# A change to a kernel

A Trainium2 kernel in Tile for eight cores. Each change is traced through the code before it is run; then its result is given, and at the end why.

## The inputs

From the reference program:

~~~python
D_MODEL = 2048
BATCH = 1
SEQ = 256
DEPTH = 2
MIX_WIDTH = D_MODEL
MLSTM_WIDTH = MIX_WIDTH // 2
MLSTM_HEADS = 4
MLSTM_DV = MLSTM_WIDTH // MLSTM_HEADS
MLSTM_DK = MLSTM_DV // 2
MLSTM_CHUNK = 64
POOL_WIDTH = MIX_WIDTH - MLSTM_WIDTH
POOL_WINDOWS = (2, 4, 8, 16)
POOL_GROUP = POOL_WIDTH // len(POOL_WINDOWS)
EVEN_SIZES = (MLSTM_HEADS * MLSTM_DK, MLSTM_HEADS * MLSTM_DK, MLSTM_WIDTH, MLSTM_WIDTH, MLSTM_HEADS, MLSTM_HEADS, POOL_WIDTH)
EVEN_IN = sum(EVEN_SIZES)
GLA_HEADS = 4
GLA_DK_TOTAL = D_MODEL // 2
GLA_DV_TOTAL = D_MODEL
GLA_DK = GLA_DK_TOTAL // GLA_HEADS
GLA_DV = GLA_DV_TOTAL // GLA_HEADS
GLA_GATE_RANK = 16
GLA_TAU = 16.0
GLA_CHUNK = 32
ODD_SIZES = (GLA_DK_TOTAL, GLA_DK_TOTAL, GLA_DV_TOTAL, GLA_DV_TOTAL, GLA_GATE_RANK)
ODD_IN = sum(ODD_SIZES)
PEER_KEYS = 128
PEER_EXPERTS = PEER_KEYS * PEER_KEYS
PEER_HEADS = 8
PEER_QDIM = 256
PEER_HALF = PEER_QDIM // 2
PEER_TOPK = 16
PEER_BLOCK = 128
N_EVEN = (DEPTH + 1) // 2
N_ODD = DEPTH // 2
def setup_float32(seed: int = 0) -> dict:
    key = jax.random.key(0)
    ks = jax.random.split(key, 21)
    f32 = jnp.float32
    def nrm(k, shape, std):
        return jax.random.normal(k, shape, f32) * std
    def gain(k, shape):
        return 1.0 + 0.02 * jax.random.normal(k, shape, f32)
    return {
        'x': jax.random.normal(ks[0], (BATCH, SEQ, D_MODEL), f32),
        'e_norm': gain(ks[1], (N_EVEN, D_MODEL)),
        'e_w_in': nrm(ks[2], (N_EVEN, D_MODEL, EVEN_IN), D_MODEL ** -0.5),
        'e_b_igate': nrm(ks[3], (N_EVEN, MLSTM_HEADS), 0.1),
        'e_b_fgate': 3.0 + nrm(ks[4], (N_EVEN, MLSTM_HEADS), 0.5),
        'e_head_gain': gain(ks[5], (N_EVEN, MLSTM_WIDTH)),
        'e_w_pool': nrm(ks[6], (N_EVEN, len(POOL_WINDOWS), POOL_GROUP, POOL_GROUP), POOL_GROUP ** -0.5),
        'e_pool_scale': gain(ks[7], (N_EVEN, POOL_WIDTH)),
        'e_w_out': nrm(ks[8], (N_EVEN, MIX_WIDTH, D_MODEL), MIX_WIDTH ** -0.5),
        'o_norm': gain(ks[9], (N_ODD, D_MODEL)),
        'o_w_in': nrm(ks[10], (N_ODD, D_MODEL, ODD_IN), D_MODEL ** -0.5),
        'o_w_gate': nrm(ks[11], (N_ODD, GLA_GATE_RANK, GLA_DK_TOTAL), GLA_GATE_RANK ** -0.5),
        'o_b_gate': nrm(ks[12], (N_ODD, GLA_DK_TOTAL), 0.1),
        'o_head_gain': gain(ks[13], (N_ODD, GLA_DV_TOTAL)),
        'o_w_out': nrm(ks[14], (N_ODD, GLA_DV_TOTAL, D_MODEL), GLA_DV_TOTAL ** -0.5),
        'f_norm': gain(ks[15], (DEPTH, D_MODEL)),
        'f_w_q': nrm(ks[16], (DEPTH, D_MODEL, PEER_HEADS * PEER_QDIM), D_MODEL ** -0.5),
        'f_sub_keys': nrm(ks[17], (DEPTH, PEER_HEADS, 2, PEER_KEYS, PEER_HALF), PEER_HALF ** -0.5),
        'f_u': nrm(ks[18], (DEPTH, PEER_EXPERTS, D_MODEL), D_MODEL ** -0.5),
        'f_v': nrm(ks[19], (DEPTH, PEER_EXPERTS, D_MODEL), PEER_HEADS ** -0.5),
        'final_norm': gain(ks[20], (D_MODEL,)),
    }
def setup_float32(seed=0):
    import zlib
    import numpy as np
    out = dict(_drawn_inputs(seed))
    spreads = {}
    factors = {'e_b_igate': 200.0, 'o_head_gain': 28.488, 'final_norm': 23.652}
    for name, (base, spread) in spreads.items():
        noise = np.random.default_rng([zlib.crc32(name.encode()), seed]).standard_normal(out[name].shape)
        drawn = base * np.exp(spread * noise) if base else spread * noise
        out[name] = jnp.asarray(drawn.astype(out[name].dtype))
    for name, factor in factors.items():
        out[name] = (out[name] * factor).astype(out[name].dtype)
    return out
def setup_inputs():
    return {k: jnp.asarray(v).astype(jnp.bfloat16) for k, v in setup_float32(0).items()}
~~~

## The kernel

This version passes the check below. Parts that the changes do not touch are left out, as marked.

~~~python
import numpy as np
import ml_dtypes
from contextlib import ExitStack
import concourse.bass as bass
import concourse.tile as tile
from concourse import mybir
from concourse.kernels.custom_comms.mesh import (
    tile_mesh_allgather_device,
    tile_mesh_alltoall_device,
)
F32 = mybir.dt.float32
BF = mybir.dt.bfloat16
HF = mybir.dt.float16
I32 = mybir.dt.int32
U8 = mybir.dt.uint8
ALU = mybir.AluOpType
AF = mybir.ActivationFunctionType
AX = mybir.AxisListType
RG = [list(range(8))]
EPS = 1e-6
CA, CB, HB = "core_a", "core_b", "hbm"
ALL = (CA, CB, HB)
HD = (CA, CB)
# ... lines 24 to 43 left out
def bc(ap, axis, n):
    a = ap.unsqueeze(axis)
    shape = list(a.shape)
    shape[axis] = n
    return a.broadcast_to(shape)
def kernel(tc, ins, outs):
    nc = tc.nc
    V, S, G, T = nc.vector, nc.scalar, nc.gpsimd, nc.tensor
    pid = nc.partition_id()
    hd = pid // 2
    hf = pid % 2
    es = ExitStack()
    def inl(name, arr, dt=np.float32):
        return nc.inline_tensor(np.ascontiguousarray(arr).astype(dt), name=name)
    with es:
        const = es.enter_context(tc.tile_pool(name="const", bufs=1))
        sm = es.enter_context(tc.tile_pool(name="sm", bufs=1))
        act = es.enter_context(tc.tile_pool(name="act", bufs=5))
        wb = es.enter_context(tc.tile_pool(name="wb", bufs=7))
        utp = es.enter_context(tc.tile_pool(name="utp", bufs=11))
        rawp = es.enter_context(tc.tile_pool(name="rawp", bufs=4))
        wk = es.enter_context(tc.tile_pool(name="wk", bufs=2))
        PS = bass.MemoryType.PSUM
        acc = es.enter_context(tc.tile_pool(name="acc", bufs=4, space=PS))
        tpp = es.enter_context(tc.tile_pool(name="tpp", bufs=2, space=PS))
        ms = es.enter_context(tc.tile_pool(name="ms", bufs=2, space=PS))
        def acc_t(dt=F32):
            return acc.tile([128, 512 if dt == F32 else 1024], dt, tag="acc", name="acc")
        def tp_t(dt=BF):
            return tpp.tile([128, 1024], dt, tag="tp", name="tp")
        def ms_t(dt=F32):
            return ms.tile([128, 512 if dt == F32 else 1024], dt, tag="ms", name="ms")
        t2p = es.enter_context(tc.tile_pool(name="t2p", bufs=6))
        xcp = es.enter_context(tc.tile_pool(name="xcp", bufs=2))
        class Carve:
            def __init__(self, name):
                self.t = act_t(name)
                self.o = 0
            def __call__(self, shape, dt):
                n = 1
                for d in shape[1:]:
# ... lines 85 to 96 left out
        def t2_t(name, shape):
            t = t2p.tile([128, 512], F32, tag="t2", name=name)
            n = 1
            for d in shape[1:]:
                n *= d
            a = t[: shape[0], :n]
            if len(shape) == 3:
                a = a.rearrange("p (a b) -> p a b", a=shape[1])
            if len(shape) == 4:
                a = a.rearrange("p (a b c) -> p a b c", a=shape[1], b=shape[2])
            return a
        def act_t(name):
            return act.tile([128, 4128], BF, tag="act", name=name)
        S.preload_act_table_set("natural_log_exp_and_others")
        def ln_set():
            tc.keep_in_program_order(S.preload_act_table_set("natural_log_exp_and_others"))
        def w8_t(name, cols):
            return wb.tile([128, 4096], BF, tag="wb", name=name)[:, : 16 * cols].rearrange("p (k c) -> p k c", k=16)
        bf16 = ml_dtypes.bfloat16
        eye = np.eye(128, dtype=np.float32)
        identb = const.tile([128, 128], BF, name="identb")
        identh = const.tile([128, 128], HF, name="identh")
        identf = const.tile([128, 128], F32, name="identf")
        onesf = const.tile([128, 128], F32, name="onesf")
        onesb = const.tile([128, 8], BF, name="onesb")
        eps_t = const.tile([128, 1], F32, name="eps_t")
        one_t = const.tile([128, 1], F32, name="one_t")
        iotab = const.tile([128, 16], BF, name="iotab")
        iotaw = const.tile([128, 128, 8], BF, name="iotaw")
        iota7 = const.tile([128, 128], I32, name="iota7")
        iota8 = const.tile([128, 256], I32, name="iota8")
        maskneg = const.tile([128, 256], F32, name="maskneg")
        mask64 = const.tile([128, 128], U8, name="mask64")
        bpool = const.tile([128, 2, 256], BF, name="bpool")
        sel = const.tile([128, 16], F32, name="sel")
# ... lines 132 to 136 left out
        e_g = const.tile([128, 16], BF, name="e_g")
# ... lines 138 to 151 left out
        wpool = const.tile([128, 2, 128], BF, name="wpool")
# ... lines 153 to 155 left out
        ones256 = const.tile([128, 256], F32, name="ones256")
# ... lines 157 to 164 left out
        bif = const.tile([128, 2], BF, name="bif")
# ... lines 166 to 181 left out
        colb = const.tile([128, 14], BF, name="colb")
        colf = const.tile([128, 14], F32, name="colf")
        ncol = [0]
        def col_load(ap1d, n):
            o = ncol[0]
            ncol[0] += n
            G.dma_start(colb[:, o : o + n], ap1d.rearrange("(n p) -> p n", p=128))
            return colf[:, o : o + n]
        gain_e = col_load(ins["e_head_gain"][0], 1)
        pscale = col_load(ins["e_pool_scale"][0], 1)
        g_f0 = col_load(ins["f_norm"][0], 2)
        g_f1 = col_load(ins["f_norm"][1], 2)
        g_o = col_load(ins["o_norm"][0], 2)
# ... lines 195 to 198 left out
        wgate_b = const.tile([16, 256], BF, name="wgate_b")
        wgate = const.tile([16, 256], F32, name="wgate")
        G.dma_start(wgate_b[:], ins["o_w_gate"][0])
        G.tensor_copy(wgate[:], wgate_b[:])
        G.dma_start(iotab[:], inl("c_iotab", np.tile(np.arange(16), (128, 1)), bf16)[:])
        G.dma_start(iotaw[:], inl("c_iotaw", np.tile(np.repeat(np.arange(128), 8).reshape(1, 128, 8), (128, 1, 1)), bf16)[:])
        G.dma_start(iota7[:], inl("c_iota7", np.tile(np.arange(128), (128, 1)), np.int32)[:])
        G.dma_start(iota8[:], inl("c_iota8", np.tile(ar, (128, 1)), np.int32)[:])
# ... lines 207 to 209 left out
        def rsqrt_cols(dst, src, n):
            lt = wk.tile([128, src.shape[1]], F32, tag="lnt%d" % src.shape[1], name="lnt")
            S.activation(lt[:], src, AF.Ln, bias=eps_t[:], scale=1.0 / n)
            S.activation(dst, lt[:], AF.Exp, scale=-0.5)
        def row_bcast(rs, dt, name):
            ps = ms_t()
            for j in range(2):
                dg = wk.tile([128, 128], F32, tag="dg", name="dg")
                V.tensor_scalar(dg[:], identf[:], rs[:, j : j + 1], None, ALU.mult)
                T.matmul(ps[:, j * 128 : j * 128 + 128], onesf[:], dg[:], start=True, stop=True)
            rb = sm.tile([128, 256], dt, tag="rb%d" % (dt == F32), name=name + "_rb")
            S.copy(rb[:], ps[:, :256])
            return rb
        class UT:
            def __init__(self, L):
                self.ud = ins["f_u"][L].rearrange("(b p) d -> p b d", p=128)
                self.n = 0
                self.raw = {}
                self.uts = []
            def load(self, b):
                if b < 16 and b not in self.raw:
                    self.raw[b] = rawp.tile([128, 2048], BF, tag="raw", name="raw")
                    nc.sync.dma_start(self.raw[b][:], self.ud[:, b, :])
            def fill(self, n, eng="VS"):
                for _ in range(n):
                    if self.n >= 32:
                        return
                    b, q = divmod(self.n, 2)
                    if q == 0:
                        self.load(b)
                        self.uts.append(utp.tile([128, 16, 128], BF, tag="ut", name="ut"))
                    raw, ut = self.raw[b], self.uts[b]
                    tp = tp_t()
                    for kk in range(8):
                        k = q * 8 + kk
                        ins_ = T.transpose(tp[:, kk * 128 : kk * 128 + 128], raw[:, k * 128 : k * 128 + 128], identb[:])
                        if kk == 0:
                            tc.keep_in_program_order(ins_)
                    dst = ut[:, q * 8 : q * 8 + 8, :].rearrange("p k e -> p (k e)")
                    if eng[self.n % len(eng)] == "S":
                        S.copy(dst, tp[:])
                    else:
                        V.tensor_copy(dst, tp[:])
                    self.n += 1
                    if q == 1:
                        self.load(b + 4)
        def peer_w(L):
            wq = w8_t("p%dwq" % L, 256)
            nc.sync.dma_start(wq, ins["f_w_q"][L].rearrange("(k p) f -> p k f", p=128))
            kb = sm.tile([128, 2, 128], BF, tag="kb", name="kb")
            nc.sync.dma_start(kb[:], ins["f_sub_keys"][L, 0].rearrange("s n c -> n s c"))
            return wq, kb
        def peer_k(pw):
            wq, kb = pw
            kT = sm.tile([128, 2, 128], F32, tag="kT", name="kT")
            tp = ms_t(BF)
            for p in range(2):
                i_ = T.transpose(tp[:, p * 128 : p * 128 + 128], kb[:, p, :], identb[:])
                if p == 0:
                    tc.keep_in_program_order(i_)
            V.tensor_copy(kT[:], tp[:, :256].rearrange("p (s n) -> p s n", s=2))
            return wq, kT
        ut0 = UT(0)
        ut1 = UT(1)
        hT = act_t("hT")[:, :4096].bitcast(HF).rearrange("p (k t) -> p k t", k=16)
        for k4 in range(4):
            tp = tp_t()
# ... lines 277 to 286 left out
        ssx = sm.tile([128, 2], F32, name="ssx")
        junkx = rawp.tile([128, 2048], BF, tag="raw", name="junkx")
        for j in range(2):
            S.activation(junkx[:], xsb[:, j, :], AF.Square, accum_out=ssx[:, j : j + 1])
        junk = sm.tile([128, 512], BF, name="junk")
        rsx = sm.tile([128, 2], F32, name="rsx")
        rsqrt_cols(rsx[:], ssx[:], 2048)
        nrsx = sm.tile([128, 2], F32, name="nrsx")
        V.tensor_scalar(nrsx[:], rsx[:], -1.0, None, ALU.mult)
        rbx = row_bcast(rsx, F32, "x")
        def out_w(wsrc, name):
            wo = w8_t(name, 256)
            nc.sync.dma_start(wo, wsrc)
            return wo
        wo_e = out_w(ins["e_w_out"][0].rearrange("(k p) f -> p k f", p=128), "eo_w")
        pw0 = peer_w(0)
        for b in range(4):
            ut0.load(b)
        ec = Carve("ec")
        sig = ec([128, 2, 128], F32)
        gif = sm.tile([128, 4], F32, name="gif")
        gj = sm.tile([128, 8], F32, name="gj")
        zBs = []
        for j in range(2):
# ... lines 311 to 314 left out
            V.scalar_tensor_tensor(gj[:], zB[:, 128:136], rsx[:, j : j + 1], sel[:, 8:16], ALU.mult, ALU.mult, accum_out=gif[:, 2 + j : 3 + j])
            V.tensor_scalar(sig[:, j, :], zB[:, 0:128], nrsx[:, j : j + 1], 44.0, ALU.mult, ALU.min)
        V.tensor_scalar(gif[:, 0:2], gif[:, 0:2], bif[:, 0:1], None, ALU.add)
        V.tensor_scalar(gif[:, 2:4], gif[:, 2:4], bif[:, 1:2], None, ALU.add)
        xres = xcp.tile([128, 2, 256], F32, tag="xc", name="xres")
        vaug = ec([128, 2, 257], HF)
        V.memset(vaug[:, :, 256:257], 1.0)
        pin = ec([128, 2, 256], HF)
        qkT = ec([128, 2, 256], HF)
        def even_qk():
            for m in range(2):
                ps = acc_t()
                for k in range(16):
                    T.matmul(ps[:, :256], wqk[:, k, m * 128 : m * 128 + 128], hT[:, k, :], start=k == 0, stop=k == 15)
                V.scalar_tensor_tensor(qkT[:, m, :], ps[:, :256], 1.0 if m == 0 else 128.0**-0.5, rbx[:], ALU.mult, ALU.mult)
        def even_v():
            for j in range(2):
                zA = acc_t()
                for k in range(16):
                    T.matmul(zA[:, :256], hT[:, k, j * 128 : j * 128 + 128], wzv[:, k, :], start=k == 0, stop=k == 15)
                S.activation(vaug[:, j, 0:256], zA[:, 0:256], AF.Copy, scale=rsx[:, j : j + 1])
        def even_p():
            for j in range(2):
                zA = acc_t()
                for k in range(16):
                    T.matmul(zA[:, :256], hT[:, k, j * 128 : j * 128 + 128], wzp[:, k, :], start=k == 0, stop=k == 15)
                V.tensor_scalar(pin[:, j, :], zA[:, 0:256], rsx[:, j : j + 1], None, ALU.mult)
# ... lines 342 to 351 left out
        S.activation(lg, ab, AF.Exp, scale=-1.0)
        S.activation(lg, lg, AF.Ln, bias=one_t[0:1, :])
        V.scalar_tensor_tensor(lf, fr, 0.0, lg, ALU.min, ALU.subtract)
        V.tensor_tensor_scan(br, ones256[0:1, :], lf, 0.0, ALU.mult, ALU.add)
        V.tensor_tensor(ar_, ir, br, ALU.subtract)
        V.tensor_tensor_scan(Mr, ones256[0:1, :], ar_, 0.0, ALU.mult, ALU.max)
        V.tensor_tensor(em, br, Mr, ALU.add)
        S.activation(em, em, AF.Exp, scale=-1.0)
        cps = ms_t()
        for j in range(2):
            T.matmul(cps[:, j : j + 1], ar_[:, j * 128 : j * 128 + 128], one_t[0:1, :], start=True, stop=True)
            T.matmul(cps[:, 2 + j : 3 + j], em[:, j * 128 : j * 128 + 128], one_t[0:1, :], start=True, stop=True)
        cols = sm.tile([128, 4], F32, name="cols")
        V.tensor_copy(cols[:], cps[:, 0:4])
        mps = ms_t()
        T.matmul(mps[:, 0:256], onesf[0:1, :], Mr, start=True, stop=True)
        negM = ec([128, 256], F32)
        S.activation(negM, mps[:, 0:256], AF.Copy, scale=-1.0)
        S.activation(sig, sig, AF.Exp)
        S.activation(sig, sig, AF.Ln, bias=one_t[:])
        S.activation(sig, sig, AF.Exp, scale=-1.0)
        even_v()
        ut0.fill(2)
        SD = []
        for s in range(2):
            n = 256 - 128 * s
            dm = ec([128, n], F32)
            V.scalar_tensor_tensor(dm, negM[:, 128 * s :], cols[:, s : s + 1], maskneg[:, :n], ALU.add, ALU.min)
            S.activation(dm, dm, AF.Exp)
            ps = acc_t()
            T.matmul(ps[:, :n], qkT[:, 1, s * 128 : s * 128 + 128], qkT[:, 0, s * 128 :], start=True, stop=True)
            sd = wk.tile([128, n], HF, tag="sd%d" % s, name="sd")
            V.tensor_tensor(sd[:], ps[:, :n], dm, ALU.mult)
            SD.append(sd)
        even_p()
        ut0.fill(2)
        ybuf = sm.tile([128, 516], BF, tag="pay", name="ybuf")[:, :512].bitcast(HF)
        hm = ec([128, 2, 128], HF)
        st = sm.tile([128, 2, 4], F32, name="st")
        for j in range(2):
            ps = acc_t()
            T.matmul(ps[:, :257], SD[0][:, j * 128 : j * 128 + 128], vaug[:, 0, :], start=True, stop=j == 0)
            if j:
                T.matmul(ps[:, :257], SD[1][:], vaug[:, 1, :], start=False, stop=True)
            V.tensor_scalar(st[:, j, 0:1], ps[:, 256:257], cols[:, 2 + j : 3 + j], None, ALU.max)
            V.tensor_scalar(st[:, j, 1:2], ps[:, 256:257], -1.0, None, ALU.mult)
            V.tensor_tensor(st[:, j, 0:1], st[:, j, 0:1], st[:, j, 1:2], ALU.max)
# ... lines 399 to 402 left out
            V.scalar_tensor_tensor(hm[:, j, :], ps[:, 0:128], st[:, j, 3:4], sig[:, j, :], ALU.mult, ALU.mult)
        tp = ms_t(HF)
        for j in range(2):
            T.transpose(tp[:, j * 128 : j * 128 + 128], hm[:, j, :], identh[:])
        V.tensor_scalar(ybuf[:, 0:256], tp[:, 0:256], gain_e[:, 0:1], None, ALU.mult)
        mixT = ec([128, 2, 256], HF)
        for ct in range(2):
            ps = acc_t()
            for j in range(2):
                T.matmul(ps[:, :256], pin[:, j, ct * 128 : ct * 128 + 128], bpool[:, j, :], start=j == 0, stop=j == 1)
            V.tensor_copy(mixT[:, ct, :], ps[:, :256])
        ps = acc_t()
# ... lines 415 to 419 left out
            for j in range(2):
                T.transpose(tp[:, i * 256 + j * 128 : i * 256 + j * 128 + 128], xs[:, j, i * 128 : i * 128 + 128], identb[:])
        S.copy(xres[:], tp[:, :512].rearrange("p (i t) -> p i t", i=2))
        ut0.fill(2)
        def gather(dst, src):
            tile_mesh_allgather_device(tc, dst, src, "R p f -> S p R f", replica_groups=RG)
        def out_proj(yall, wo, xold, name):
            xnew = xcp.tile([128, 2, 256], F32, tag="xc", name=name + "_x")
            for i in range(2):
                ps = acc_t()
                n = 0
                for (sl, off, kt) in yall:
                    T.matmul(ps[:, :256], wo[:, kt, i * 128 : i * 128 + 128], sl[:, off : off + 256], start=n == 0, stop=n == 15)
                    n += 1
                V.tensor_tensor(xnew[:, i, :], ps[:, :256], xold[:, i, :], ALU.add)
            return xnew
        def norm_gather(x, gcol, name, dt, fills):
            pay = sm.tile([128, 516], dt, tag="pay", name=name + "_pay")
            sq = sm.tile([128, 2, 256], BF, tag="sq", name=name + "_sq")
            for i in range(2):
                V.tensor_scalar(pay[:, i * 256 : i * 256 + 256], x[:, i, :], gcol[:, i : i + 1], None, ALU.mult)
                S.activation(sq[:, i, :], x[:, i, :], AF.Square)
            ps = ms_t()
            for j in range(2):
                for i in range(2):
                    T.matmul(ps[:, j : j + 1], sq[:, i, j * 128 : j * 128 + 128], onesb[:, 0:1], start=i == 0, stop=i == 1)
            V.tensor_copy(pay[:, 512:516].bitcast(F32), ps[:, 0:2])
            al = act_t(name + "_all").bitcast(dt).rearrange("p (c f) -> p c f", c=8)
            gather(al.bitcast(F32), pay[:].bitcast(F32))
            fills()
            ss = sm.tile([128, 2], F32, tag="ss", name=name + "_ss")
            V.tensor_reduce(ss[:], al[:, :, 512:516].bitcast(F32).rearrange("p c j -> p j c"), AX.X, ALU.add)
            rs = sm.tile([128, 2], F32, tag="rs", name=name + "_rs")
            rsqrt_cols(rs[:], ss[:], 2048)
            return al, rs
        def hk(al, k):
            return al[:, k // 2, (k % 2) * 256 : (k % 2) * 256 + 256]
        def peer(L, x, gcol, pw, ut, fills, mid, post):
            nm = "p%d" % L
            dt = HF if L == 0 else BF
            wq, kT = pw
            al, rs = norm_gather(x, gcol, nm, dt, fills)
            vd = ins["f_v"][L].rearrange("(b p) d -> p b d", p=128)
            vts = []
            def vload(s):
                vts.append(w8_t("vt", 256))
                d_ = nc.sync.dma_start(vts[s], vd[:, :, s * 256 : s * 256 + 256])
                if s == 0:
                    tc.keep_in_program_order(d_)
            for s in range(5):
                vload(s)
            nrs = sm.tile([128, 2], F32, tag="nrs", name=nm + "nrs")
            V.tensor_scalar(nrs[:], rs[:], -1.0, None, ALU.mult)
            qT = t2_t(nm + "qT", [128, 2, 256])
            for p in range(2):
                ps = acc_t()
                for k in range(16):
                    T.matmul(ps[:, :256], wq[:, k, p * 128 : p * 128 + 128], hk(al, k), start=k == 0, stop=k == 15)
                S.copy(qT[:, p, :], ps[:, :256])
            rb = row_bcast(rs, dt, nm)
            aln = act_t(nm + "aln")[:, :4096].bitcast(dt).rearrange("p (k t) -> p k t", k=16)
            for c in range(4):
                V.tensor_tensor(
                    aln[:, c * 4 : c * 4 + 4, :].rearrange("p (c i) t -> p c i t", i=2),
                    al[:, c * 2 : c * 2 + 2, 0:512].rearrange("p c (i t) -> p c i t", i=2),
                    bc(bc(rb[:], 1, 2), 1, 2),
                    ALU.mult,
                )
            sc = t2_t(nm + "sc", [128, 2, 2, 128])
            for j in range(2):
                ps = ms_t()
                for p in range(2):
                    T.matmul(ps[:, p * 128 : p * 128 + 128], qT[:, p, j * 128 : j * 128 + 128], kT[:, p, :], start=True, stop=True)
                V.scalar_tensor_tensor(
                    sc[:, j].bitcast(I32),
# ... lines 495 to 500 left out
            top = sm.tile([128, 2, 2, 16], F32, tag="top", name=nm + "top")
            tmp = sm.tile([128, 256], F32, tag="mr", name=nm + "mr")
# ... lines 503 to 508 left out
            cv = sm.tile([128, 2, 16], F32, tag="cv", name=nm + "cv")
# ... lines 510 to 519 left out
            ti = sm.tile([128, 2, 2, 16], I32, tag="ti", name=nm + "ti")
            tib = sm.tile([128, 2, 2, 16], BF, tag="tib", name=nm + "tib")
            V.tensor_scalar(ti[:].rearrange("p a b c -> p (a b c)"), top[:].bitcast(I32).rearrange("p a b c -> p (a b c)"), 127, None, ALU.bitwise_and)
            V.tensor_copy(tib[:], ti[:])
            ij = sm.tile([128, 2, 2, 16], I32, tag="ij", name=nm + "ij")
            ijb = sm.tile([128, 2, 2, 16], BF, tag="ijb", name=nm + "ijb")
# ... lines 526 to 529 left out
            pay = sm.tile([128, 2, 3, 16], BF, tag="lpay", name=nm + "lpay")
            eq = sm.tile([128, 2, 256], BF, tag="eq", name=nm + "eq")
# ... lines 532 to 542 left out
            wx = sm.tile([128, 2, 16], F32, tag="wx", name=nm + "wx")
            wst = sm.tile([128, 2, 4], F32, tag="wst", name=nm + "wst")
            for j in range(2):
                V.tensor_scalar(wst[:, j, 0:1], cv[:, j, 0:1], nrs[:, j : j + 1], None, ALU.mult)
                S.activation(wx[:, j, :], cv[:, j, :], AF.Exp, bias=wst[:, j, 0:1], scale=rs[:, j : j + 1], accum_out=wst[:, j, 1:2])
                V.reciprocal(wst[:, j, 2:3], wst[:, j, 1:2])
                V.tensor_scalar(pay[:, j, 2, :], wx[:, j, :], wst[:, j, 2:3], None, ALU.mult)
            ge = act_t(nm + "ge")[:, :4096].rearrange("p (b t) -> p b t", b=16)
            def u_gemm(lo, hi):
                for b2 in range(lo, hi):
                    ps = acc_t()
                    for b in range(2):
                        for k in range(16):
                            T.matmul(ps[:, b * 256 : b * 256 + 256], ut.uts[b2 * 2 + b][:, k, :], aln[:, k, :], start=k == 0, stop=k == 15)
                    g_ = S.activation(ge[:, b2 * 2 : b2 * 2 + 2, :].rearrange("p b t -> p (b t)"), ps[:], AF.Gelu)
                    if b2 == 0:
                        tc.keep_in_program_order(g_)
            u_gemm(0, 4)
            lall = sm.tile([128, 8, 96], BF, tag="lall", name=nm + "lall")
            gather(lall[:], pay[:].rearrange("p a b c -> p (a b c)"))
            lc = sm.tile([128, 2, 3, 128], BF, tag="lc", name=nm + "lc")
            V.tensor_copy(
# ... lines 565 to 571 left out
            L3 = sm.tile([128, 3, 32], BF, tag="L3", name=nm + "L3")
            V.tensor_copy(L3[:], lt[:, :768].rearrange("p (q t) -> p q t", q=3)[:, :, bass.ds(pid * 32, 32)])
            Gs = act_t(nm + "Gs")[:, :4096].rearrange("p (s e t) -> p s e t", s=8, t=32)
            for c in range(4):
                oh1 = t2_t(nm + "oh1", [128, 512]).bitcast(BF).rearrange("p (e t) -> p e t", t=8)
                oh2 = t2_t(nm + "oh2", [128, 512]).bitcast(BF).rearrange("p (e t) -> p e t", t=8)
                V.tensor_tensor(oh2, iotaw[:], bc(L3[:, 1, c * 8 : c * 8 + 8], 1, 128), ALU.is_equal)
                V.tensor_tensor(oh2, oh2, bc(L3[:, 2, c * 8 : c * 8 + 8], 1, 128), ALU.mult)
                V.tensor_tensor(oh1, iotaw[:], bc(L3[:, 0, c * 8 : c * 8 + 8], 1, 128), ALU.is_equal)
                for h in range(2):
                    ps = ms_t()
                    for tt in range(4):
                        T.matmul(ps[:, tt * 128 : tt * 128 + 128], oh2[:, :, h * 4 + tt], oh1[:, :, h * 4 + tt], start=True, stop=True)
                    dst = Gs[:, :, :, c * 8 + h * 4 : c * 8 + h * 4 + 4].rearrange("p s e t -> p t s e")
                    src = ps[:].rearrange("p (t s e) -> p t s e", t=4, s=8)
                    S.copy(dst, src)
            Gr = act_t(nm + "Gr")[:, :4096]
            tile_mesh_alltoall_device(
                tc,
# ... lines 591 to 594 left out
            Gv = Gr.rearrange("p (r e t) -> p e r t", r=8, t=32)
            ut.fill(32, "S")
            u_gemm(4, 8)
            ln_set()
            mid()
            for b4 in range(4):
                gv_ = ge[:, b4 * 4 : b4 * 4 + 4, :].rearrange("p b (r t) -> p b r t", r=8)
                V.tensor_tensor(gv_, gv_, Gv[:, b4 * 4 : b4 * 4 + 4], ALU.mult)
            y2 = act_t(nm + "y2")[:, :4096].rearrange("p (s f) -> p s f", s=8)
            for s in range(8):
                if s >= len(vts):
                    vload(s)
                vt = vts[s]
                ps = acc_t()
                for i in range(2):
                    for b in range(16):
                        T.matmul(ps[:, i * 256 : i * 256 + 256], vt[:, b, i * 128 : i * 128 + 128], ge[:, b, :], start=b == 0, stop=b == 15)
                S.copy(y2[:, s, :], ps[:])
            rv = act_t(nm + "rv")[:, :4096].rearrange("p (r f) -> p r f", r=8)
            tile_mesh_alltoall_device(tc, rv, y2, replica_groups=RG)
            post()
            xnew = xcp.tile([128, 2, 256], F32, tag="xc", name=nm + "x")
            for i in range(2):
# ... lines 618 to 620 left out
                V.tensor_tensor(xnew[:, i, :], ps[:, :256], x[:, i, :], ALU.add)
            return xnew
        yall = act_t("yall")[:, :4096].bitcast(HF).rearrange("p (c f) -> p c f", c=8)
        gather(yall, ybuf)
        pw0 = peer_k(pw0)
        ut0.fill(6)
        x1 = out_proj([(yall[:, c, :], i * 256, i * 8 + c) for i in range(2) for c in range(8)], wo_e, xres, "eo")
        def odd_load():
            ow = ins["o_w_in"][0].rearrange("(k p) f -> p k f", p=128)
            wgl = sm.tile([128, 16, 16], BF, name="wgl")
            nc.sync.dma_start(wgl[:], ow[:, :, 6144:6160])
            wq = w8_t("owq", 256)
            nc.sync.dma_start(wq, ow[:, :, bass.ds(hd * 256, 256)])
            wkk = w8_t("owk", 256)
            nc.sync.dma_start(wkk, ow[:, :, bass.ds(hd * 256 + 1024, 256)])
            wr = w8_t("owr", 256)
            nc.sync.dma_start(wr, ow[:, :, bass.ds(pid * 256 + 4096, 256)])
            wv = []
            wv.append(w8_t("owv0", 256))
            nc.sync.dma_start(wv[0], ow[:, :, bass.ds(pid * 256 + 2048, 256)])
            wv.append(w8_t("owv1", 256))
            nc.sync.dma_start(wv[1], ow[:, :, bass.ds(hd * 512 - hf * 256 + 2304, 256)])
            return wgl, wq, wkk, wr, wv
        def mid0():
            for b in range(4):
                ut1.load(b)
        x2 = peer(0, x1, g_f0, pw0, ut0, lambda: ut0.fill(6), mid0, lambda: ut1.fill(6))
        wgl, wq, wkk, wr, wv = odd_load()
        al, rs = norm_gather(x2, g_o, "od", HF, lambda: ut1.fill(4))
        rb = row_bcast(rs, F32, "od")
        ps = acc_t()
        for k in range(16):
            T.matmul(ps[0:16, :256], wgl[:, k, :], hk(al, k), start=k == 0, stop=k == 15)
        glT = t2_t("glT", [16, 256])
        V.tensor_tensor(glT, ps[0:16, :256], rb[0:16, :], ALU.mult)
        lsp = ms_t()
        for i in range(2):
            T.matmul(lsp[:, i * 256 : i * 256 + 256], wgate[:, i * 128 : i * 128 + 128], glT, start=True, stop=True)
        lg = t2_t("olg", [128, 2, 256])
        lab = t2_t("olab", [128, 2, 256])
# ... lines 661 to 664 left out
        S.activation(lab, lab, AF.Exp, scale=-1.0)
        S.activation(lab, lab, AF.Ln, bias=one_t[:])
        V.scalar_tensor_tensor(lg, lg, 0.0, lab, ALU.min, ALU.subtract)
        for i in range(2):
            V.tensor_tensor_scan(bb[:, i], ones256[:], lg[:, i], 0.0, ALU.mult, ALU.add)
        oc = Carve("oc")
        qk = oc([128, 2, 2, 256], F32)
        for m, w in ((0, wq), (1, wkk)):
            for i in range(2):
                ps = acc_t()
                for k in range(16):
                    T.matmul(ps[:, :256], w[:, k, i * 128 : i * 128 + 128], hk(al, k), start=k == 0, stop=k == 15)
                if m == 0:
                    V.scalar_tensor_tensor(qk[:, m, i, :], ps[:, :256], 1.0 / 16.0, rb[:], ALU.mult, ALU.mult)
                else:
                    V.tensor_tensor(qk[:, m, i, :], ps[:, :256], rb[:], ALU.mult)
        IT = 1.0 / 16.0
        ex = t2_t("oex", [128, 2, 256])
        xx = t2_t("oxx", [128, 2, 256])
        qA = sm.tile([128, 2, 128], BF, name="qA")
        kA = sm.tile([128, 2, 128], BF, name="kA")
        qB = sm.tile([128, 2, 2, 64], BF, name="qB")
        kB = sm.tile([128, 2, 2, 64], BF, name="kB")
        qD = sm.tile([128, 2, 256], BF, name="qD")
        kD = sm.tile([128, 2, 256], BF, name="kD")
# ... lines 690 to 694 left out
        V.tensor_tensor(qA[:], qk[:, 0, :, 128:256], ex[:, :, 128:256], ALU.mult)
        b4 = lambda t_: t_.rearrange("p i (n l) -> p i n l", n=2)
        xx2 = t2_t("oxx2", [128, 2, 256])
        ex2 = t2_t("oex2", [128, 2, 256])
# ... lines 699 to 715 left out
        S.activation(ex3, xx3, AF.Exp, scale=IT)
        V.tensor_tensor(qD[:], qk[:, 0], ex3, ALU.mult)
        ex4 = t2_t("oex4", [128, 2, 256])
        S.activation(ex4, xx3, AF.Exp, scale=-IT)
        V.tensor_tensor(kD[:], qk[:, 1], ex4, ALU.mult)
        attA = sm.tile([128, 128], BF, name="attA")
# ... lines 722 to 725 left out
        att = sm.tile([128, 2, 128], BF, name="att")
# ... lines 727 to 737 left out
        nrs = sm.tile([128, 2], F32, name="onrs")
        V.tensor_scalar(nrs[:], rs[:], -1.0, None, ALU.mult)
        for j in range(2):
            ps = acc_t()
            for k in range(16):
                T.matmul(ps[:, :256], hk(al, k)[:, j * 128 : j * 128 + 128], wr[:, k, :], start=k == 0, stop=k == 15)
            er = wk.tile([128, 256], F32, tag="er", name="er")
            V.tensor_scalar(er[:], ps[:, :256], nrs[:, j : j + 1], 44.0, ALU.mult, ALU.min)
            S.activation(er[:], er[:], AF.Exp)
            S.activation(er[:], er[:], AF.Ln, bias=one_t[:])
            S.activation(er[:], er[:], AF.Exp, scale=-1.0)
            V.scalar_tensor_tensor(sil[:, j, :], ps[:, :256], rs[:, j : j + 1], er[:], ALU.mult, ALU.mult)
        vv = oc([128, 2, 512], BF)
        for j in range(2):
            ps = acc_t()
            for h in range(2):
                for k in range(16):
                    T.matmul(ps[:, h * 256 : h * 256 + 256], hk(al, k)[:, j * 128 : j * 128 + 128], wv[h][:, k, :], start=k == 0, stop=k == 15)
            S.activation(vv[:, j, :], ps[:], AF.Copy, scale=rs[:, j : j + 1])
        wo_o = out_w(ins["o_w_out"][0].rearrange("(k p) f -> p k f", p=128), "oo_w")
        pw1 = peer_w(1)
        ut1.fill(2, "V")
        ob = sm.tile([128, 2, 256], BF, name="oob")
        st2 = sm.tile([128, 2, 2], F32, name="st2")
        for j in range(2):
            ps = acc_t()
            if j == 0:
                T.matmul(ps[:], att[:, 0, :], vv[:, 0, :], start=True, stop=True)
            else:
                T.matmul(ps[:], attA[:], vv[:, 0, :], start=True, stop=False)
                T.matmul(ps[:], att[:, 1, :], vv[:, 1, :], start=False, stop=True)
            S.activation(junk[:, :512], ps[:], AF.Square, accum_out=st2[:, j, 0:1])
            rsqrt_cols(st2[:, j, 1:2], st2[:, j, 0:1], 512)
            V.scalar_tensor_tensor(ob[:, j, :], ps[:, :256], st2[:, j, 1:2], sil[:, j, :], ALU.mult, ALU.mult)
        yo = sm.tile([128, 516], BF, tag="pay", name="yo")[:, :512]
# ... lines 773 to 778 left out
        yall2 = act_t("yall2")[:, :4096].rearrange("p (c f) -> p c f", c=8)
        gather(yall2, yo)
        pw1 = peer_k(pw1)
        ut1.fill(6)
        x3 = out_proj([(yall2[:, c, :], i * 256, c * 2 + i) for c in range(8) for i in range(2)], wo_o, x2, "oo")
        x4 = peer(1, x3, g_f1, pw1, ut1, lambda: ut1.fill(6), lambda: None, lambda: None)
        fb = sm.tile([128, 2, 256], BF, name="fb")
        sq = sm.tile([128, 2, 256], BF, tag="sq", name="fsq")
        for i in range(2):
            V.tensor_scalar(fb[:, i, :], x4[:, i, :], g_fin[:, i : i + 1], None, ALU.mult)
            S.activation(sq[:, i, :], x4[:, i, :], AF.Square)
        pay = sm.tile([128, 516], BF, tag="pay", name="fpay")
        ps = ms_t()
# ... lines 792 to 802 left out
        ss = sm.tile([128, 2], F32, tag="ss", name="fss")
        V.tensor_reduce(ss[:], fal[:, :, 512:516].bitcast(F32).rearrange("p c j -> p j c"), AX.X, ALU.add)
        rs = sm.tile([128, 2], F32, tag="rs", name="frs")
        rsqrt_cols(rs[:], ss[:], 2048)
        fo = act_t("fo")[:, :4096].rearrange("p (j c d) -> p j c d", j=2, c=8)
        od = outs[0][0].rearrange("(j p) (c d) -> p j c d", p=128, c=8)
# ... lines 809 to 817 left out
~~~

## The check

Each version is built for the chip and then run in the instruction-level simulator with its race detector on. The run must end, and the outputs must be finite and agree with the reference within bounds. A version can fail by a data race, a semaphore race, a deadlock, NaN or inf, wrong values, a read of memory that it has not written, or a refusal by the build. The simulator fills memory that was never written with NaN and refuses most reads of bytes that still belong to an earlier tile. Tile gives a tile its slot at its first write; tiles of one tag take their slots in the order in which the code first writes them, while other ready work may be reordered; a deadlock over slots is found when the kernel is built.

## Change 1, to the kernel above

~~~diff
--- before.py
+++ after.py
@@ -220,23 +220,31 @@
             rb = sm.tile([128, 256], dt, tag="rb%d" % (dt == F32), name=name + "_rb")
             S.copy(rb[:], ps[:, :256])
             return rb
+        def qdma(dst, src, pin=True):
+            if pin:
+                tc.keep_in_program_order(S.dma_start(dst, src))
+            else:
+                nc.sync.dma_start(dst, src)
         class UT:
             def __init__(self, L):
                 self.ud = ins["f_u"][L].rearrange("(b p) d -> p b d", p=128)
                 self.n = 0
                 self.raw = {}
                 self.uts = []
-            def load(self, b):
-                if b < 16 and b not in self.raw:
-                    self.raw[b] = rawp.tile([128, 2048], BF, tag="raw", name="raw")
-                    nc.sync.dma_start(self.raw[b][:], self.ud[:, b, :])
+            def loads(self, n, pin=True):
+                for _ in range(n):
+                    b = len(self.raw)
+                    if b < 16:
+                        self.raw[b] = rawp.tile([128, 2048], BF, tag="raw", name="raw")
+                        qdma(self.raw[b][:], self.ud[:, b, :], pin)
             def fill(self, n, eng="VS"):
                 for _ in range(n):
                     if self.n >= 32:
                         return
                     b, q = divmod(self.n, 2)
                     if q == 0:
-                        self.load(b)
+                        if b not in self.raw:
+                            self.loads(min(4, 16 - b))
                         self.uts.append(utp.tile([128, 16, 128], BF, tag="ut", name="ut"))
                     raw, ut = self.raw[b], self.uts[b]
                     tp = tp_t()
@@ -251,8 +259,6 @@
                     else:
                         V.tensor_copy(dst, tp[:])
                     self.n += 1
-                    if q == 1:
-                        self.load(b + 4)
         def peer_w(L):
             wq = w8_t("p%dwq" % L, 256)
             nc.sync.dma_start(wq, ins["f_w_q"][L].rearrange("(k p) f -> p k f", p=128))
@@ -300,8 +306,7 @@
             return wo
         wo_e = out_w(ins["e_w_out"][0].rearrange("(k p) f -> p k f", p=128), "eo_w")
         pw0 = peer_w(0)
-        for b in range(4):
-            ut0.load(b)
+        ut0.loads(4, pin=False)
         ec = Carve("ec")
         sig = ec([128, 2, 128], F32)
         gif = sm.tile([128, 4], F32, name="gif")
@@ -371,7 +376,6 @@
         S.activation(sig, sig, AF.Ln, bias=one_t[:])
         S.activation(sig, sig, AF.Exp, scale=-1.0)
         even_v()
-        ut0.fill(2)
         SD = []
         for s in range(2):
             n = 256 - 128 * s
@@ -384,7 +388,7 @@
             V.tensor_tensor(sd[:], ps[:, :n], dm, ALU.mult)
             SD.append(sd)
         even_p()
-        ut0.fill(2)
+        ut0.fill(1, "V")
         ybuf = sm.tile([128, 516], BF, tag="pay", name="ybuf")[:, :512].bitcast(HF)
         hm = ec([128, 2, 128], HF)
         st = sm.tile([128, 2, 4], F32, name="st")
@@ -420,7 +424,7 @@
             for j in range(2):
                 T.transpose(tp[:, i * 256 + j * 128 : i * 256 + j * 128 + 128], xs[:, j, i * 128 : i * 128 + 128], identb[:])
         S.copy(xres[:], tp[:, :512].rearrange("p (i t) -> p i t", i=2))
-        ut0.fill(2)
+        ut0.fill(2, "VS")
         def gather(dst, src):
             tile_mesh_allgather_device(tc, dst, src, "R p f -> S p R f", replica_groups=RG)
         def out_proj(yall, wo, xold, name):
@@ -454,7 +458,7 @@
             return al, rs
         def hk(al, k):
             return al[:, k // 2, (k % 2) * 256 : (k % 2) * 256 + 256]
-        def peer(L, x, gcol, pw, ut, fills, mid, post):
+        def peer(L, x, gcol, pw, ut, fills, mid, steps, post):
             nm = "p%d" % L
             dt = HF if L == 0 else BF
             wq, kT = pw
@@ -463,11 +467,7 @@
             vts = []
             def vload(s):
                 vts.append(w8_t("vt", 256))
-                d_ = nc.sync.dma_start(vts[s], vd[:, :, s * 256 : s * 256 + 256])
-                if s == 0:
-                    tc.keep_in_program_order(d_)
-            for s in range(5):
-                vload(s)
+                qdma(vts[s], vd[:, :, s * 256 : s * 256 + 256])
             nrs = sm.tile([128, 2], F32, tag="nrs", name=nm + "nrs")
             V.tensor_scalar(nrs[:], rs[:], -1.0, None, ALU.mult)
             qT = t2_t(nm + "qT", [128, 2, 256])
@@ -476,7 +476,10 @@
                 for k in range(16):
                     T.matmul(ps[:, :256], wq[:, k, p * 128 : p * 128 + 128], hk(al, k), start=k == 0, stop=k == 15)
                 S.copy(qT[:, p, :], ps[:, :256])
-            rb = row_bcast(rs, dt, nm)
+                if p == 0:
+                    rb = row_bcast(rs, dt, nm)
+            for s in range(5):
+                vload(s)
             aln = act_t(nm + "aln")[:, :4096].bitcast(dt).rearrange("p (k t) -> p k t", k=16)
             for c in range(4):
                 V.tensor_tensor(
@@ -555,9 +558,9 @@
                         for k in range(16):
                             T.matmul(ps[:, b * 256 : b * 256 + 256], ut.uts[b2 * 2 + b][:, k, :], aln[:, k, :], start=k == 0, stop=k == 15)
                     g_ = S.activation(ge[:, b2 * 2 : b2 * 2 + 2, :].rearrange("p b t -> p (b t)"), ps[:], AF.Gelu)
-                    if b2 == 0:
-                        tc.keep_in_program_order(g_)
+                    tc.keep_in_program_order(g_)
             u_gemm(0, 4)
+            ut.fill(32 - ut.n - 4 if ut.n < 28 else 0, "S")
             lall = sm.tile([128, 8, 96], BF, tag="lall", name=nm + "lall")
             gather(lall[:], pay[:].rearrange("p a b c -> p (a b c)"))
             lc = sm.tile([128, 2, 3, 128], BF, tag="lc", name=nm + "lc")
@@ -597,19 +600,22 @@
             u_gemm(4, 8)
             ln_set()
             mid()
+            vload(5)
+            vload(6)
             for b4 in range(4):
                 gv_ = ge[:, b4 * 4 : b4 * 4 + 4, :].rearrange("p b (r t) -> p b r t", r=8)
                 V.tensor_tensor(gv_, gv_, Gv[:, b4 * 4 : b4 * 4 + 4], ALU.mult)
             y2 = act_t(nm + "y2")[:, :4096].rearrange("p (s f) -> p s f", s=8)
             for s in range(8):
-                if s >= len(vts):
-                    vload(s)
                 vt = vts[s]
                 ps = acc_t()
                 for i in range(2):
                     for b in range(16):
                         T.matmul(ps[:, i * 256 : i * 256 + 256], vt[:, b, i * 128 : i * 128 + 128], ge[:, b, :], start=b == 0, stop=b == 15)
                 S.copy(y2[:, s, :], ps[:])
+                if s == 0:
+                    vload(7)
+                steps(s)
             rv = act_t(nm + "rv")[:, :4096].rearrange("p (r f) -> p r f", r=8)
             tile_mesh_alltoall_device(tc, rv, y2, replica_groups=RG)
             post()
@@ -623,30 +629,42 @@
         yall = act_t("yall")[:, :4096].bitcast(HF).rearrange("p (c f) -> p c f", c=8)
         gather(yall, ybuf)
         pw0 = peer_k(pw0)
-        ut0.fill(6)
+        ut0.fill(5)
+        ut0.loads(4)
         x1 = out_proj([(yall[:, c, :], i * 256, i * 8 + c) for i in range(2) for c in range(8)], wo_e, xres, "eo")
-        def odd_load():
+        owd = {}
+        def odd_load(s):
             ow = ins["o_w_in"][0].rearrange("(k p) f -> p k f", p=128)
-            wgl = sm.tile([128, 16, 16], BF, name="wgl")
-            nc.sync.dma_start(wgl[:], ow[:, :, 6144:6160])
-            wq = w8_t("owq", 256)
-            nc.sync.dma_start(wq, ow[:, :, bass.ds(hd * 256, 256)])
-            wkk = w8_t("owk", 256)
-            nc.sync.dma_start(wkk, ow[:, :, bass.ds(hd * 256 + 1024, 256)])
-            wr = w8_t("owr", 256)
-            nc.sync.dma_start(wr, ow[:, :, bass.ds(pid * 256 + 4096, 256)])
-            wv = []
-            wv.append(w8_t("owv0", 256))
-            nc.sync.dma_start(wv[0], ow[:, :, bass.ds(pid * 256 + 2048, 256)])
-            wv.append(w8_t("owv1", 256))
-            nc.sync.dma_start(wv[1], ow[:, :, bass.ds(hd * 512 - hf * 256 + 2304, 256)])
-            return wgl, wq, wkk, wr, wv
+            cols = {
+                1: ("q", hd * 256),
+                2: ("k", hd * 256 + 1024),
+                3: ("r", pid * 256 + 4096),
+                4: ("v0", pid * 256 + 2048),
+                5: ("v1", hd * 512 - hf * 256 + 2304),
+            }
+            if s in cols:
+                nm_, off = cols[s]
+                owd[nm_] = w8_t("ow" + nm_, 256)
+                qdma(owd[nm_], ow[:, :, bass.ds(off, 256)])
+            if s == 6:
+                owd["o"] = w8_t("oo_w", 256)
+                qdma(owd["o"], ins["o_w_out"][0].rearrange("(k p) f -> p k f", p=128))
+                wgl = sm.tile([128, 16, 16], BF, name="wgl")
+                qdma(wgl[:], ow[:, :, 6144:6160])
+                owd["gl"] = wgl
         def mid0():
-            for b in range(4):
-                ut1.load(b)
-        x2 = peer(0, x1, g_f0, pw0, ut0, lambda: ut0.fill(6), mid0, lambda: ut1.fill(6))
-        wgl, wq, wkk, wr, wv = odd_load()
-        al, rs = norm_gather(x2, g_o, "od", HF, lambda: ut1.fill(4))
+            ut1.loads(4)
+        def steps0(s):
+            odd_load(s)
+        def fills0():
+            ut0.loads(4)
+            ut0.fill(8, "VSVSVSVV")
+        x2 = peer(0, x1, g_f0, pw0, ut0, fills0, mid0, steps0, lambda: ut1.fill(5, "VSVSV"))
+        wgl, wq, wkk, wr, wv, wo_o = owd["gl"], owd["q"], owd["k"], owd["r"], (owd["v0"], owd["v1"]), owd["o"]
+        def fills_o():
+            ut1.fill(3, "VSV")
+            ut1.loads(4)
+        al, rs = norm_gather(x2, g_o, "od", HF, fills_o)
         rb = row_bcast(rs, F32, "od")
         ps = acc_t()
         for k in range(16):
@@ -678,6 +696,7 @@
                     V.scalar_tensor_tensor(qk[:, m, i, :], ps[:, :256], 1.0 / 16.0, rb[:], ALU.mult, ALU.mult)
                 else:
                     V.tensor_tensor(qk[:, m, i, :], ps[:, :256], rb[:], ALU.mult)
+        pw1 = peer_w(1)
         IT = 1.0 / 16.0
         ex = t2_t("oex", [128, 2, 256])
         xx = t2_t("oxx", [128, 2, 256])
@@ -754,9 +773,7 @@
                 for k in range(16):
                     T.matmul(ps[:, h * 256 : h * 256 + 256], hk(al, k)[:, j * 128 : j * 128 + 128], wv[h][:, k, :], start=k == 0, stop=k == 15)
             S.activation(vv[:, j, :], ps[:], AF.Copy, scale=rs[:, j : j + 1])
-        wo_o = out_w(ins["o_w_out"][0].rearrange("(k p) f -> p k f", p=128), "oo_w")
-        pw1 = peer_w(1)
-        ut1.fill(2, "V")
+        ut1.fill(4, "VS")
         ob = sm.tile([128, 2, 256], BF, name="oob")
         st2 = sm.tile([128, 2, 2], F32, name="st2")
         for j in range(2):
@@ -779,9 +796,13 @@
         yall2 = act_t("yall2")[:, :4096].rearrange("p (c f) -> p c f", c=8)
         gather(yall2, yo)
         pw1 = peer_k(pw1)
-        ut1.fill(6)
+        ut1.fill(4)
+        ut1.loads(4)
         x3 = out_proj([(yall2[:, c, :], i * 256, c * 2 + i) for c in range(8) for i in range(2)], wo_o, x2, "oo")
-        x4 = peer(1, x3, g_f1, pw1, ut1, lambda: ut1.fill(6), lambda: None, lambda: None)
+        def fills1():
+            ut1.loads(4)
+            ut1.fill(7, "VSVSVSV")
+        x4 = peer(1, x3, g_f1, pw1, ut1, fills1, lambda: None, lambda s: None, lambda: None)
         fb = sm.tile([128, 2, 256], BF, name="fb")
         sq = sm.tile([128, 2, 256], BF, tag="sq", name="fsq")
         for i in range(2):
~~~

### Trace

1. Hunks in order.
- `qdma`: a DMA from the ACT queue, pinned by `tc.keep_in_program_order`, or an unpinned SP one.
- `UT.loads(n)`: writes the next n tiles of tag "raw" (`rawp`, bufs=4). `fill` loses `self.load(b + 4)`.
- Even part: `ut0.loads(4, pin=False)`; the fills become 1, 2 and 5, then `ut0.loads(4)`.
- `peer`: new `steps`; `vload` goes through `qdma`; `row_bcast` moves inside the p loop; every Gelu is pinned; an extra fill follows `u_gemm(0, 4)`; vt5 to vt7 move (tag "wb", bufs=7).
- `odd_load(s)`: spread over the steps, with `oo_w` and `wgl` at s=6.
- `fills0`, `fills_o`, `fills1`: new mixes of loads and fills. `peer_w(1)` moves up to after `qk`.

2. Tag "wb". Before `peer(0)` the two newest tiles are `wo_e` and `p0wq`. vt0 to vt4 take the other five slots: one not used before and four whose readers come earlier in the code. `vload(7)` comes after the matmuls of s=0 and can reuse vt0. `steps(1)` writes `owq` after vt1's matmuls, and s=2 to 5 follow likewise. `oo_w` at s=6 follows vt6's readers. `p1wq` then reuses vt7, read at s=7. In layer 1, vt0 to vt4 follow q, k, r, v0 and v1, all read by then; vt5 and vt6 follow `oo_w` and `p1wq`. No cycle arises here.

3. Names and operands. `owd["q"]`, "k", "r", "v0", "v1", "o" and "gl" are all written at steps 1 to 6, before `wgl, wq, wkk, wr, wv, wo_o = ...`. Column offsets match the removed ones (6144:6160, `hd * 256 + 1024`, and so on). Layer 1 passes `lambda s: None`. `rb` is made at p == 0 from `rs`, which exists before the loop. The Trainium skill's DMA page lists ACT as an HWDGE issuer for plain copies, and these are BF to BF, with no cast. `wgl` keeps its size, so no space is added.

4. ut0, raw tiles. The first load gives raw 0..3. `fill(1)` does n=0; `fill(2)` n=1,2; `fill(5)` n=3..7. So n=8, with raw 0..3 all read. `ut0.loads(4)` then writes raw 4..7, and each slot's last transposes are earlier in the code. This closes.

5. `fills0` begins with `ut0.loads(4)` at len(raw)=8, so it writes raw 8..11. The four slots hold raw 4..7. Is anything between the two load calls a reader of raw 4..7? Between them stand `out_proj` and `norm_gather` up to `fills()`; neither reads raw. The first readers are the transposes at n=8..15 in `ut0.fill(8, "VSVSVSVV")`, which follow the four DMAs. Thus four tiles are requested while four unread tiles fill the pool.

6. Can the transposes move ahead? Ready work may be reordered, but each DMA is held by `tc.keep_in_program_order(S.dma_start(dst, src))`, and the first transpose of each half block by `tc.keep_in_program_order(ins_)`. If the pins form one order, the DMA of raw 8 precedes the transpose n=8; raw 8 needs raw 4 released, and that release needs n=8 and n=9. That is a cycle at the first trip.

7. Does it close if a pin orders only work on its own engine? PE may then run n=8 into tp slot 0 and n=9 into tp slot 1 (`tpp` bufs=2). Raw 4 is released and the raw 8 DMA may go. n=8 is copied by V, so n=10 gets tp slot 0. n=9 is copied by `S.copy`, which follows the four ACT DMAs in the code. If the pin holds later ACT work behind it, that copy waits for the DMA of raw 11. n=10 is copied by V, so n=11 gets tp slot 0; its `S.copy` waits for the DMA of raw 11 too. n=12 needs a tp slot, and both wait for those copies; raw 6 is not released; the raw 10 DMA does not go. The cycle closes again.
Only if the unpinned S copy may pass the pinned DMA does this resolve: the copies go first, and raw 9..11 follow n=11, 13 and 15. The printed lines do not define the pin further.

8. The old form for comparison: `self.load(b + 4)` came after q == 1, so a load always followed the transposes that freed its slot. That ordering left with the removed lines.

9. ut1. `mid0` loads 0..3 after `ut.fill(32, "S")` has read every ut0 block. Post `fill(5)` does n=0..4; `fills_o` `fill(3)` n=5..7, then loads 4..7: slots free. `fill(4, "VS")` n=8..11 and `fill(4)` n=12..15, then loads 8..11: free. `fills1` loads 12..15 while raw 8..11 are unread, the same shape as step 5. `fill(7)` reaches n=22 only, so raw 11's second half is n=23, in the `ut.fill(32 - ut.n - 4 ...)` after `u_gemm(0, 4)`. The pinned DMA of raw 15 therefore also precedes the pinned Gelus of that `u_gemm`, while its slot is freed after them in the code. Also `uts[11]` at n=22 needs `uts[0]` free (utp bufs=11), read by the matmuls of b2=0. With an ordered pin this is a second cycle.

10. Remaining fill of layer 0: `fill(12, "S")` does n=16..27, and at b=12 it loads 12..15 with raw 8..11 read at n=16..23 just before. This closes. uts 8..13 reuse blocks read by `u_gemm(0, 4)`. Tile generates the data semaphores, so no value or race fault shows elsewhere.

11. Weighing: the one fault met is raw 8..11 asked for ahead of the readers of raw 4..7 with four slots and pinned order, repeated in `fills1`. Two of the three readings of the pin give a slot cycle, found when the kernel is built. Should the pin be weak, the version would pass, the riskiest access being the raw 15 DMA, ordered by the release after n=23. A deadlock is the forecast.

Verdict before the run: it deadlocks (chance of passing: 36 in 100).

### Result

The version passed the check.

## Why change 1 passed

A near version read memory that it had not written, or went out of bounds:

~~~text
concourse.bass_interp.WorkerFailure: Worker process crashed during simulation: 1 (exit code 1), 2 (exit code 1), 3 (exit code 1), 4 (exit code 1), 5 (exit code 1), 6 (exit code 1), 7 (exit code 1), 8 (exit code 1)
Worker 1 raised RuntimeError: Attempt to read data for sbuf tensor ut_760 (id: 85) accessed memory that's uninitialized
(The other workers' errors are in this exception's `raised`, and on stderr.)
~~~

From that version to this one:

~~~diff
--- before.py
+++ after.py
@@ -659,5 +659,5 @@
         def fills0():
             ut0.loads(4)
-            ut0.fill(7, "VSVSVSV")
+            ut0.fill(8, "VSVSVSVV")
         x2 = peer(0, x1, g_f0, pw0, ut0, fills0, mid0, steps0, lambda: ut1.fill(5, "VSVSV"))
         wgl, wq, wkk, wr, wv, wo_o = owd["gl"], owd["q"], owd["k"], owd["r"], (owd["v0"], owd["v1"]), owd["o"]
~~~

The tight place is a count. `u_gemm(0, 4)` reads `ut.uts[b2 * 2 + b][:, k, :]` for blocks 0 to 7 and all 16 values of k, so 16 half-block fills must precede it in the code. In layer 0 the changed fills give 1 + 2 + 5 = 8, and `ut0.fill(8, "VSVSVSVV")` brings n to exactly 16. Layer 1 has 5 + 3 + 4 + 4 + 7 = 23.

The near version's `ut0.fill(7, "VSVSVSV")` stopped at 15. Block 7 then held k 0 to 7 only. Its other half came from the new `ut.fill(32 - ut.n - 4 if ut.n < 28 else 0, "S")`, which stands after the reading matmuls. Tile derives dependencies from code order, so nothing made the read wait. The message names `ut_760`, likely layer 0's block 7, the eighth of eleven slots and still partly unwritten.

The rule, from the code plus the simulator's message: every half must be written in the code before its matmul.

The early raw loads also held: the run shows that the pinned `S.dma_start` did not stop the transposes that free its slots, nor the copies that free their `tp` tiles.

On a chip. No chip run of this version is shown, and a pass in the simulator leaves that open.

The trace in hindsight. Step 7 set out the reading that resolves the loads: unpinned copies may pass the pinned DMAs. Step 11 then counted readings ("Two of the three readings of the pin give a slot cycle") and forecast a deadlock from a rule for `keep_in_program_order` that was assumed. The stated check lets other ready work be reordered, and the copies in `fill` are not pinned. The first transpose of each half is pinned, and that of n=8 stands after the raw 8 DMA in the code although the DMA needs it, so the run also rules out step 6's reading that all pins form one order.

Step 9's second cycle is false too, once that one order is ruled out. The matmuls for b2 = 0 to 3 fit the four `acc` buffers with no Gelu finished, so blocks 0 to 7 can be read, `uts[0]` released and n=23 transposed before the pinned Gelus. The passing version has both arrangements and builds.

No step compared the fill count with `u_gemm(0, 4)`. Step 5 lists n=8..15 but not that blocks 0 to 7 need all sixteen. "No value or race fault shows elsewhere" in step 10 skipped that sum; `b2 * 2 + b` and `range(16)` show it. Step 10 also misstates the slots: `utp` has 11 buffers, so in layer 0 blocks 8 to 10 take slots not used before, and of step 10's blocks 8 to 13 only blocks 11 to 13 reuse slots that `u_gemm(0, 4)` read.

To carry over. When a change moves staged fills around their consumer, add up the fills written before each consumer and compare them with the highest block and half it reads. A pin whose effect is not printed does not by itself prove a slot cycle.
